# A change to a kernel

A Trainium2 kernel in raw Bass. Each change is traced through the code before it is run; then its result is given, and at the end why.

## The inputs

From the reference program:

~~~python
D_MODEL = 1024
BATCH = 1
SEQ = 512
DEPTH = 1
N_META = 16
EPS = 1e-6
NEG = -1e30
M_HEADS = 8
M_DQK = 64
M_DV = 128
M_CHUNK = 64
A_HEADS = 8
A_NOPE = 128
A_ROPE = 64
A_DV = 128
Q_LORA = 256
KV_LORA = 128
ROPE_THETA = 10000.0
Q_BLOCK = 128
N_EXPERTS = 32
TOP_K = 4
D_FF = 1024
SWIGLU_ALPHA = 1.702
SWIGLU_LIMIT = 7.0
MOE_BLOCK = 128
IN_SIZES = (M_HEADS * M_DQK, M_HEADS * M_DQK, M_HEADS * M_DV, M_HEADS * M_DV,
            2 * M_HEADS, 2 * M_HEADS, Q_LORA, KV_LORA, A_ROPE, 2 * D_MODEL)
D_IN = sum(IN_SIZES)
IN_OFFSETS = tuple(int(s) for s in np.cumsum(IN_SIZES)[:-1])
kernel_name = 'hybrid_mlstm_mla_moe_encoder'
_drawn_inputs = setup_inputs
def setup_inputs(seed: int = 0) -> dict:
    key = jax.random.key(seed)
    ks = jax.random.split(key, 22)
    f32 = jnp.float32
    def nrm(k, shape, scale):
        return jax.random.normal(k, shape, f32) * scale
    def gain(k, shape):
        return 1.0 + 0.02 * jax.random.normal(k, shape, f32)
    f_bias = jnp.linspace(3.0, 6.0, M_HEADS, dtype=f32)[None, None, :]
    return {
        'x': nrm(ks[0], (BATCH, SEQ, D_MODEL), 1.0),
        'meta_tokens': nrm(ks[1], (N_META, D_MODEL), 1.0),
        'norm_mix': gain(ks[2], (DEPTH, D_MODEL)),
        'w_in': nrm(ks[3], (DEPTH, D_MODEL, D_IN), D_MODEL ** -0.5),
        'm_b_i': nrm(ks[4], (DEPTH, 2, M_HEADS), 0.1),
        'm_b_f': f_bias + nrm(ks[5], (DEPTH, 2, M_HEADS), 0.1),
        'm_norm': gain(ks[6], (DEPTH, M_HEADS, M_DV)),
        'w_m_proj': nrm(ks[7], (DEPTH, M_HEADS * M_DV, D_MODEL), (M_HEADS * M_DV) ** -0.5),
        'a_w_uq': nrm(ks[8], (DEPTH, Q_LORA, A_HEADS, A_NOPE + A_ROPE), Q_LORA ** -0.5),
        'a_w_ukv': nrm(ks[9], (DEPTH, KV_LORA, A_HEADS, A_NOPE + A_DV), KV_LORA ** -0.5),
        'a_norm_q': gain(ks[10], (DEPTH, Q_LORA)),
        'a_norm_kv': gain(ks[11], (DEPTH, KV_LORA)),
        'w_a_proj': nrm(ks[12], (DEPTH, A_HEADS * A_DV, D_MODEL), (A_HEADS * A_DV) ** -0.5),
        'w_out': nrm(ks[13], (DEPTH, D_MODEL, D_MODEL), D_MODEL ** -0.5),
        'norm_ffn': gain(ks[14], (DEPTH, D_MODEL)),
        'w_router': nrm(ks[15], (DEPTH, D_MODEL, N_EXPERTS), D_MODEL ** -0.5),
        'b_router': nrm(ks[16], (DEPTH, N_EXPERTS), 0.01),
        'w1': nrm(ks[17], (DEPTH, N_EXPERTS, D_MODEL, 2 * D_FF), D_MODEL ** -0.5),
        'b1': nrm(ks[18], (DEPTH, N_EXPERTS, 2 * D_FF), 0.01),
        'w2': nrm(ks[19], (DEPTH, N_EXPERTS, D_FF, D_MODEL), D_FF ** -0.5),
        'b2': nrm(ks[20], (DEPTH, N_EXPERTS, D_MODEL), 0.01),
        'norm_final': gain(ks[21], (D_MODEL,)),
    }
def setup_inputs(seed=0):
    import zlib
    import numpy as np
    out = dict(_drawn_inputs(seed))
    spreads = {}
    factors = {'m_b_i': 22.425,
     'a_norm_q': 5.521,
     'a_norm_kv': 4.253,
     'b1': 21.918,
     'b2': 25.136,
     'norm_final': 7.527,
     'm_norm': 6.429,
     'norm_ffn': 2.782,
     'b_router': 3.472}
    for name, (base, spread) in spreads.items():
        noise = np.random.default_rng([zlib.crc32(name.encode()), seed]).standard_normal(out[name].shape)
        drawn = base * np.exp(spread * noise) if base else spread * noise
        out[name] = __import__('jax').numpy.asarray(drawn.astype(out[name].dtype))
    for name, factor in factors.items():
        out[name] = (out[name] * factor).astype(out[name].dtype)
    return out
~~~

## The kernel

This version passes the check below. Parts that the changes do not touch are left out, as marked.

~~~python
import numpy as np
from contextlib import ExitStack
import concourse.bass as bass
from concourse import mybir
F32 = mybir.dt.float32
BF16 = mybir.dt.bfloat16
I32 = mybir.dt.int32
ALU = mybir.AluOpType
ACT = mybir.ActivationFunctionType
AX = mybir.AxisListType
P = 128
D = 1024
KT = D // P
T = 512
META = 16
MT = T // P
TK = T + META
H = 8
PAIRS = H // 2
DQK, DV = 64, 128
NOPE, ROPE, ADV = 128, 64, 128
QL, KVL = 256, 128
E = 32
TOPK = 4
FF = 1024
BANK = 512
SLOT = 2048
SLOTS = 12
NEG = -1e30
EPS = 1e-6
C_Q, C_K, C_V, C_O = 0, 512, 1024, 2048
C_IF, C_CQ, C_CKV, C_KR, C_G = 3072, 3104, 3360, 3488, 3552
C_MISC = C_G - C_IF
CAP = 96
TT = CAP // 32
QR = D // 4
NQ = 18
MAXOVER = T * TOPK // (CAP + 1)
OVW = 24
SPARE = CAP
ROUND = 12582912.0
AT_H, AT_END = MT + 1, 2 * MT + 1
ACT_ML, DVE_ML, DVE_AT, DVE_MX = 24, 41, 27, 1
K_ID, K_ONE, K_MF, K_MB, K_US, K_IO, K_EPS, K_HALF, K_QTR, K_SEL, K_KNO, K_END = 0, 128, 256, 384, 512, 640, 672, 673, 674, 676, 708, 836
def constant_tables():
# ... lines 46 to 63 left out
    rope = np.stack([np.tile(cos, (4, 1)), np.concatenate([-sin, sin, -sin, sin])], 1)
    dim = np.arange(ROPE)
    row, other = 32 * (dim // 16) + H + dim % 16, (dim + half) % ROPE
    rope_k = np.zeros((P, 2, TK), np.float32)
    rope_k[row, 0] = cos[dim % half]
    rope_k[row, 1] = np.where(dim < half, 1, -1)[:, None].astype(np.float32) * sin[dim % half]
    perm = np.zeros((P, 2, P), np.float32)
    for h0 in (0, ROPE):
        perm[row, 0, h0 + dim] = 1
        perm[row, 1, h0 + other] = 1
    pair = np.zeros((P, MT, TOPK, 2), np.float32)
    pair[:, :, :, 0] = (np.arange(P)[:, None] + P * np.arange(MT)[None, :])[:, :, None]
    spare = np.zeros((32, NQ, E, 2), np.float32)
    spare[:, :, :, 0] = T + np.arange(32)[:, None, None] + 32 * (np.arange(NQ) % TT)[None, :, None]
    return {"c_table": c, "c_rope": np.ascontiguousarray(rope), "c_rope_k": rope_k, "c_perm": perm, "c_pair": pair.reshape(P, -1),
            "c_spare": spare.reshape(32, -1)}
class Steps:
    def __init__(self, eng, sem, start=0, per=None):
        self.eng, self.sem, self.start, self.per, self.n = eng, sem, start, per, 0
    def did(self, ins):
        ins.then_inc(self.sem, 1)
        self.n += 1
    def settle(self):
        self.eng.wait_ge(self.sem, self.start + self.n)
    def alone(self, ins):
        self.did(ins)
        self.settle()
    def end(self):
        assert self.per is None or self.per == self.n, (self.per, self.n)
        return self.n
def program(nc, x, meta, norm_mix, w_in, m_b_i, m_b_f, m_norm, w_m_proj, w_uq, w_ukv, a_norm_q,
            a_norm_kv, w_a_proj, w_out, norm_ffn, w_router, b_router, w1, b1, w2, b2, norm_final,
            c_table, c_rope, c_rope_k, c_perm, c_pair, c_spare, out):
    with ExitStack() as ctx:
        build(ctx, nc, x, meta, norm_mix, w_in, m_b_i, m_b_f, m_norm, w_m_proj, w_uq, w_ukv,
              a_norm_q, a_norm_kv, w_a_proj, w_out, norm_ffn, w_router, b_router, w1, b1, w2, b2,
              norm_final, c_table, c_rope, c_rope_k, c_perm, c_pair, c_spare, out)
def build(ctx, nc, x, meta, norm_mix, w_in, m_b_i, m_b_f, m_norm, w_m_proj, w_uq, w_ukv, a_norm_q,
          a_norm_kv, w_a_proj, w_out, norm_ffn, w_router, b_router, w1, b1, w2, b2, norm_final,
          c_table, c_rope, c_rope_k, c_perm, c_pair, c_spare, out):
    def sb(name, cols, dt=F32, rows=P):
        return ctx.enter_context(nc.sbuf_tensor(name, [rows, cols], dt))
    def sem(name):
        return ctx.enter_context(nc.semaphore(name))
    def dram(name, shape, dt):
        return nc.dram_tensor(name, shape, dt, kind="Internal").ap()
    def view(t, at, *dims):
        n = 1
        for d in dims:
            n *= d
        v = t[:, at:at + n]
        if len(dims) == 2:
            v = v.rearrange("p (a b) -> p a b", a=dims[0])
        elif len(dims) == 3:
            v = v.rearrange("p (a b c) -> p a b c", a=dims[0], b=dims[1])
        return v
# ... lines 120 to 122 left out
    before = ct[:, K_US:K_US + P]
# ... lines 124 to 127 left out
    xs = view(x_sb, 0, MT, D)
    ring = sb("ring", SLOTS * SLOT)
    uT_sb = sb("uT_sb", KT * TK)
# ... lines 131 to 143 left out
    def col(*dims):
        n = 1
        for d in dims:
            n *= d
        at_small[0] += n
        assert at_small[0] <= 1800, at_small
        return view(small, at_small[0] - n, *dims)
# ... lines 151 to 166 left out
    PS = ctx.enter_context(nc.psum_tensor("PS", [P, 8, BANK], F32))
# ... lines 168 to 170 left out
    x_tile_in = [sem(f"x_tile_in{m}") for m in range(MT + 1)]
# ... lines 172 to 177 left out
    KA = 280
    pe_misc = sem("pe_misc")
    CKV_DONE, IF_DONE, SUM_KV_DONE, CQ_DONE, KR_DONE, SUM_Q_DONE, GATES_TURNED = range(1, 8)
# ... lines 181 to 208 left out
    tab = view(tabs, 0, TT, E, 2)
# ... lines 210 to 217 left out
    gains_in, wr_in, b1f_in, b1_ready, b1_selected, xt_ready, xt_stored, pe_xt, xtT_ready, pe_lg = map(sem, (
        "gains_in", "wr_in", "b1f_in", "b1_ready", "b1_selected", "xt_ready", "xt_stored", "pe_xt", "xtT_ready", "pe_lg"))
    ex_in, ex_ready, sel_ready, pe_pos, pos_used, xtT0_ready, wrg_ready, rows_ready, table_ready, spare_in, placed, tab_in, idx4_ready = map(sem, (
        "ex_in", "ex_ready", "sel_ready", "pe_pos", "pos_used", "xtT0_ready", "wrg_ready", "rows_ready", "table_ready", "spare_in", "placed", "tab_in", "idx4_ready"))
    g_all_ready, pe_gT, gT_ready, pe_b2, b2_added, acc_in = map(sem, ("g_all_ready", "pe_gT", "gT_ready", "pe_b2", "b2_added", "acc_in"))
    chunk_in = [sem(f"chunk_in{c}") for c in range(SLOTS)]
    xg_in, y_out = [[sem(f"{name}{n}") for n in range(2)] for name in ("xg_in", "y_out")]
    idx_ready, pe_tx, xgT_ready, w1_used, w2_used, pe_hid, hid_used = map(sem, (
        "idx_ready", "pe_tx", "xgT_ready", "w1_used", "w2_used", "pe_hid", "hid_used"))
    g_ready, s_ready, act_ready, pe_ta, actT_ready, pe_y, y_ready = map(sem, (
        "g_ready", "s_ready", "act_ready", "pe_ta", "actT_ready", "pe_y", "y_ready"))
    tabo_in, idx_ov_ready = sem("tabo_in"), sem("idx_ov_ready")
    expert_steps = sem("expert_steps")
    out_ready, out_stored = sem("out_ready"), sem("out_stored")
    def slot(n):
        return n * SLOT
    HALF = TK // 2
    w_misc = view(hm_sb, 0, KT, C_MISC)
    w_if = view(ring, slot(3), KT, P)
    perm = view(ring, slot(3) + KT * P, 2, P)
    un = view(ring, slot(4), 2, D)
    junk = view(ring, slot(5), SLOT)
    meta_sb = view(ring, slot(6), D)
    root = view(ring, slot(7), SLOT)
    zif, g_tmp, lf_hi = (view(mix_sb, (2 + n) * TK, TK) for n in range(3))
    li_row, lf_row, b_row = (view(at_sb, n * TK, TK) for n in range(3))
# ... lines 244 to 248 left out
    ORDER = (0, 1, 2, MT, 3)
    wq_s, wk_s = view(ring, slot(0), KT, P), view(ring, slot(0) + KT * P, KT, P)
    wv_s, wo_s = view(ring, slot(1), KT, 2 * DV), view(ring, slot(2), KT, 2 * DV)
    DEC = 9 * T
    def dec_f(hh, j):
        return view(ring, slot(3) + hh * DEC + j * T, T)
    def dec_b(hh, j):
        return view(ring, slot(3) + hh * DEC + (5 + j) * T, T)
    def diagonal(hh, d):
        at = slot(3) + hh * DEC + d * 5 * T
        return view(ring, at, MT, T + P)[:, :, 0:P]
# ... lines 260 to 289 left out
    wap = w_a_proj.rearrange("(k p) n -> p k n", p=P)
    wop = w_out.rearrange("(k p) n -> p k n", p=P)
    w_r = view(w_r_sb, 0, KT, E)
    gain_f, gain_l = view(at_sb, 0, D), view(at_sb, D, D)
    xt = view(hm_sb, 0, MT, D)
    xtT = [view(uT_sb, n * D, KT, P) for n in range(2)]
    sq_junk = view(uT_sb, KT * T - D, D)
    rt = [view(at_sb, 2 * D + n * MT * E, MT, E) for n in range(16)]
    (lg, gt, eq, eqn, sel, ex, rank, qn_r, drow, tmp_r) = rt[:10]
    selk, prod, prod_g = (view(at_sb, 2 * D + n * MT * E, TOPK, E) for n in range(10, 13))
    ov_cmp, ov_tmp = view(uT_sb, 0, OVW, E), view(uT_sb, D, OVW, E)
    b2_sb = view(low_sb, 1024, D)
    xg = [view(mix_sb, n * TT * QR, TT, QR) for n in range(2)]
    xgT = [view(mix_sb, (2 + n) * TT * QR, KT, CAP) for n in range(2)]
    act_sb = view(mix_sb, 4 * TT * QR, TT, QR)
    actT = view(hm_sb, 0, KT, CAP)
    y_sb = [view(hm_sb, (1 + n) * TT * QR, TT, QR) for n in range(2)]
    s_sb, g_sb = view(hm_sb, 3 * TT * QR, TT, QR), view(hm_sb, 4 * TT * QR, TT, QR)
    l_sb = view(low_sb, 0, TT, QR)
    b1_f = view(low_sb, 0, 2 * FF)
    b1_by = b1_part.rearrange("p (c n) -> p c n", c=2)
    CHUNK_SLOT = [0, 1, 2, 3, 8, 9, 10, 11, 4, 5, 6, 7]
    w1_c = [view(ring, slot(CHUNK_SLOT[c]), 2, FF) for c in range(8)]
    w2_c = [view(ring, slot(CHUNK_SLOT[8 + c]), 2, D) for c in range(4)]
    w1v = w1.rearrange("e (k p) n -> p e k n", p=P)
    w2v = w2.rearrange("e (k p) n -> p e k n", p=P)
    def bank(b):
        return PS[:, b, :]
    def group(pe, out, pairs):
        for n, (w, r) in enumerate(pairs):
            last = nc.tensor.matmul(out, w, r, start=n == 0, stop=n == len(pairs) - 1)
        return last
    def halves(b):
        return PS[:, b:b + 2, 0:HALF]
    def in_two(t):
        return t.rearrange("p (a b) -> p a b", a=2)
    def passed(eng):
        eng.sem_inc(waits_passed, 1)
    def overflow(eng):
        eng.wait_ge(table_ready, 1)
        return eng.value_load(over_i[0:1, 2 * OVW:2 * OVW + 1], min_val=0, max_val=MAXOVER)
    block = ctx.enter_context(nc.Block())
    @block.sync
    def _(sp):
        def load_x(m):
            dst, src = (xs[:, m, :], x[m * P:(m + 1) * P, :]) if m < MT else (meta_sb[0:META, :], meta)
            sp.dma_start(dst, src).then_inc(x_tile_in[m], 16)
        load_x(0)
        sp.dma_start(ct[:, :], c_table).then_inc(const_in, 16)
        load_x(1)
        load_x(MT)
# ... lines 341 to 343 left out
        sp.dma_start(w_misc[:, :, 0:C_CKV - C_IF], win[:, :, C_IF:C_CKV]).then_inc(misc_in, 16)
        sp.dma_start(rope_k, c_rope_k).then_inc(rope_in, 16)
        sp.dma_start(perm, c_perm).then_inc(rope_in, 16)
        def load_ml(i, again):
            if again:
                sp.wait_ge(pe_k, i)
            sp.dma_start(wq_s, win[:, :, bass.ds(i * P + C_Q, P)]).then_inc(ml_w[0], 16)
            sp.dma_start(wk_s, win[:, :, bass.ds(i * P + C_K, P)]).then_inc(ml_w[0], 16)
            if again:
                sp.wait_ge(pe_v, i)
            sp.dma_start(wv_s, win[:, :, bass.ds(i * (2 * DV) + C_V, 2 * DV)]).then_inc(ml_w[1], 16)
            if again:
                sp.wait_ge(pe_o, i * 2)
            sp.dma_start(wo_s, win[:, :, bass.ds(i * (2 * DV) + C_O, 2 * DV)]).then_inc(ml_w[2], 16)
# ... lines 358 to 361 left out
        def load_at(i, again):
            if again:
                sp.wait_ge(pe_av2, i)
            for k in range(2):
                for c, w0, w in ((0, 0, NOPE), (2 * NOPE, NOPE, ROPE)):
                    sp.dma_start(w_q[:, k, c:c + 2 * w].rearrange("p (h n) -> p h n", h=2),
                                 wuq[:, k, bass.ds(i * 2, 2), w0:w0 + w]).then_inc(at_w, 16)
            sp.dma_start(w_kv, wukv[:, bass.ds(i * (2 * (NOPE + ADV)), 2 * (NOPE + ADV))]).then_inc(at_w, 16)
        def load_gates(par, n, src, at, j):
            sp.dma_start(w_f[par][n], src[:, :, bass.ds(j * P + at, P)]).then_inc(gx_w[2 * par + n], 16)
        load_at(0, False)
        sp.wait_ge(decay_ready, 2 * PAIRS)
        sp.dma_start(rope_q, c_rope[:, :, 0:T]).then_inc(rope_in, 16)
        sp.wait_ge(pe_pv, 2 * PAIRS)
        for par in range(2):
# ... lines 377 to 397 left out
        sp.wait_ge(mix_ready, 2 * KT + 1)
        sp.dma_start(gain_f, norm_ffn.partition_broadcast(P)).then_inc(gains_in, 16)
        sp.dma_start(gain_l, norm_final.partition_broadcast(P)).then_inc(gains_in, 16)
        def load_w1(k, e):
            sp.dma_start(w1_c[k].rearrange("p c n -> p (c n)"),
                         w1v[:, bass.ds(e, 1), k, :].rearrange("p e n -> p (e n)")).then_inc(chunk_in[k], 16)
        def load_w2(c, e):
            sp.dma_start(w2_c[c], w2v[:, bass.ds(e, 1), 2 * c:2 * c + 2, :].rearrange("p e k n -> p (e k) n")).then_inc(chunk_in[8 + c], 16)
        def load_up(i, e):
            for k in range(KT):
                if k < KT - 1:
                    sp.wait_ge(w1_used, i * (KT - 1) + (k + 2 - KT))
                else:
                    sp.wait_ge(pe_hid, i)
                load_w1(k, e)
        def load_down(i, e):
            for c in range(4):
                if c < 3:
                    sp.wait_ge(w2_used, i * 3 + (c - 2))
                else:
                    sp.wait_ge(pe_y, i)
                load_w2(c, e)
        for k in range(KT):
            load_w1(k, 0)
        def store_xt(m):
            sp.wait_ge(xt_ready, m + 1)
            sp.dma_start(xt_rows[m * P:(m + 1) * P, :], xt[:, m, :]).then_inc(xt_stored, 16)
        for m in range(MT - 1):
            store_xt(m)
        sp.wait_ge(pe_h, 2 * MT)
        for c in range(4):
            load_w2(c, 0)
        store_xt(MT - 1)
        sp.wait_ge(placed, 16 * MT * TOPK)
        for j in range(2):
            sp.dma_start(tab[32 * j:32 * j + 32].rearrange("p q e v -> p (q e v)"),
                         tab_by[:, 0:TT].rearrange("p q e v -> p (q e v)")).then_inc(tab_in, 16)
        load_up(1, 1)
        with sp.Fori(2, E) as i:
            load_up(i, i)
            load_down(i - 1, i - 1)
        load_down(E - 1, E - 1)
        over = overflow(sp)
        with sp.If(over > 0):
            with sp.Fori(0, over) as n:
                sp.wait_ge(y_out[0], n * 48 + 24 * E)
                expert = sp.value_load(over_i[0:1, bass.ds(n, 1)], min_val=0, max_val=E - 1)
                first = sp.value_load(over_i[0:1, bass.ds(n + OVW, 1)], min_val=0, max_val=NQ - TT)
                for j in range(4):
                    sp.dma_start(tab_ov[32 * j:32 * j + 32], tab_by[:, bass.ds(first, TT), bass.ds(expert, 1), :].rearrange("p q e v -> p q (e v)")).then_inc(tabo_in, 16)
                load_up(n + E, expert)
                load_down(n + E, expert)
        sp.wait_ge(y_out[0], over * 48 + 24 * E)
        sp.wait_ge(y_out[1], 24 * E)
        for m in range(MT):
            sp.dma_start(xs[:, m, :], acc_rows[m * P:(m + 1) * P, :]).then_inc(x_tile_in[m], 16)
        for m in range(MT):
            sp.wait_ge(out_ready, m + 1)
            sp.dma_start(out[m * P:(m + 1) * P, :], xt[:, m, :]).then_inc(out_stored, 16)
        sp.wait_ge(out_stored, 16 * MT)
    @block.gpsimd
    def _(pool):
        st = Steps(pool, pool_steps)
        with nc.allow_non_contiguous_dma(reason="small vectors turned to columns"):
            pool.dma_start(g_q, a_norm_q.rearrange("(k p) -> p k", p=P)).then_inc(small_in, 16)
            pool.dma_start(g_kv, a_norm_kv.rearrange("(k p) -> p k", p=P)).then_inc(small_in, 16)
# ... lines 464 to 484 left out
        for rows in (xt_rows, acc_rows):
            pool.dma_start(rows[T:T + SPARE, :], zeros[0:SPARE, :]).then_inc(spare_zeroed, 16)
        base = st.end()
        nc.gpsimd.memset(v_sb[:, 0:MT, :, DV:DV + 1], 1.0).then_inc(ones_ready, 1)
# ... lines 489 to 492 left out
        with pool.Fori(0, PAIRS) as i:
            st = Steps(pool, pool_steps, i * 2 + base, 2)
            for hh in range(2):
                for d in range(2):
                    src = m_dram[bass.ds(i * 2 + (32 * d + hh), 1), :]
                    pool.dma_start(m_bc[:, hh, d, :], src.partition_broadcast(P)).then_inc(ml_m, 16)
            for hh in range(2):
                pool.wait_ge(hss_ready, i * 2 + (hh + 1))
# ... lines 501 to 517 left out
        st = Steps(pool, pool_steps, base_p)
        pool.dma_start(pair.rearrange("p m k v -> p (m k v)"), c_pair).then_inc(wr_in, 16)
        pool.dma_start(w_r, w_router.rearrange("(k p) n -> p k n", p=P)).then_inc(wr_in, 16)
        pool.dma_start(b_r, b_router.partition_broadcast(P)).then_inc(wr_in, 16)
        with nc.allow_non_contiguous_dma(reason="a small vector turned to columns"):
            pool.dma_start(g_ffn, norm_ffn.rearrange("(k p) -> p k", p=P)).then_inc(wr_in, 16)
        pool.wait_ge(wr_in, 64)
        nc.gpsimd.tensor_tensor(w_r, w_r, g_ffn.unsqueeze(2).broadcast_to([P, KT, E]), ALU.mult).then_inc(wrg_ready, 1)
        pool.dma_start(tab_by.rearrange("p q e v -> p (q e v)"), c_spare).then_inc(spare_in, 16)
        pool.wait_ge(ao_ready, H + 1)
        pool.dma_start(b1_f[0:E, :], b1).then_inc(b1f_in, 16)
# ... lines 529 to 537 left out
        def root_h(m):
            pool.wait_ge(sumsq_x, AT_H + m + 1)
            st.alone(nc.gpsimd.tensor_scalar(rstd[:, m:m + 1], ss[:, m:m + 1], 1.0 / D, EPS, ALU.mult, ALU.add))
            nc.gpsimd.tensor_tensor(rstd[:, m:m + 1], rstd[:, m:m + 1], half_col, ALU.pow).then_inc(rstd_ready, 1)
        def place(m):
            pool.wait_ge(rows_ready, m + 1)
            for k in range(TOPK):
                n = m * TOPK + k
                pool.indirect_dma_start(out=tab_dram, out_offset=bass.IndirectOffsetOnAxis(ap=drow_i[:, n:n + 1], axis=0),
                                        in_=pair[:, m, k, :], in_offset=None).then_inc(placed, 16)
# ... lines 548 to 557 left out
        def gather(n, idx):
            for t in range(TT):
                pool.indirect_dma_start(out=xg[n][:, t, :], out_offset=None, in_=xt_dram,
                                        in_offset=bass.IndirectOffsetOnAxis(ap=idx[t], axis=0)).then_inc(xg_in[n], 16)
        def add_rows(n, idx):
            for t in range(TT):
                pool.indirect_dma_start(out=acc_dram, out_offset=bass.IndirectOffsetOnAxis(ap=idx[:, t:t + 1], axis=0),
                                        in_=y_sb[n][:, t, :], in_offset=None, compute_op=ALU.add).then_inc(y_out[n], 16)
        def gather_expert(n, e, at):
            pool.wait_ge(pe_tx, e * 2 - 2)
            passed(pool)
            nc.gpsimd.tensor_copy(idx_g[n].unsqueeze(2), idx4[:, :, bass.ds(e, 1)]).then_inc(idx_ready, 1)
            pool.wait_ge(idx_ready, at)
            passed(pool)
            gather(n, [idx_g[n][:, t:t + 1] for t in range(TT)])
        def add_expert(n, e, at, again=True):
            pool.wait_ge(y_ready, e + 2)
            if again:
                pool.wait_ge(y_out[1 - n], (e + n) * 24)
            passed(pool)
            nc.gpsimd.tensor_copy(idx_s[n].unsqueeze(2), idx4[:, :, bass.ds(e, 1)]).then_inc(idx_ready, 1)
            pool.wait_ge(idx_ready, at)
            passed(pool)
            add_rows(n, idx_s[n])
# ... lines 582 to 584 left out
            gather(e % 2, [idx4[:, t, e:e + 1] for t in range(TT)])
        for m in range(MT):
            pool.wait_ge(b2_added, 2 * m + 2)
            pool.dma_start(acc_rows[m * P:(m + 1) * P, :], xs[:, m, :]).then_inc(acc_in, 16)
        pool.wait_ge(acc_in, 16 * MT)
        for e in range(2):
            add_expert(e, e, 2 * e + 1, e > 0)
            gather_expert(e, e + 4, 2 * e + 2)
        with pool.Fori(1, E // 2 - 2) as i:
            for n in range(2):
                add_expert(n, i * 2 + n, i * 4 + (1 + 2 * n))
                gather_expert(n, i * 2 + (4 + n), i * 4 + (2 + 2 * n))
        for e in range(E - 4, E):
            add_expert(e % 2, e, e + E - 3)
        over = overflow(pool)
        with pool.If(over > 0):
            with pool.Fori(0, over) as n:
                pool.wait_ge(idx_ov_ready, n + 1)
                pool.wait_ge(y_out[0], n * 48 + 24 * E)
                pool.wait_ge(y_out[1], 24 * E)
                passed(pool)
                gather(0, [idx_ov[:, t:t + 1] for t in range(TT)])
                pool.wait_ge(y_ready, n + (E + 2))
                passed(pool)
                add_rows(0, idx_ov)
        for m in range(MT):
            pool.wait_ge(sumsq_x, AT_END + m + 1)
            st.alone(nc.gpsimd.tensor_scalar(rstd[:, m:m + 1], ss[:, m:m + 1], 1.0 / D, EPS, ALU.mult, ALU.add))
            nc.gpsimd.tensor_tensor(rstd[:, m:m + 1], rstd[:, m:m + 1], half_col, ALU.pow).then_inc(rstd_ready, 1)
    @block.scalar
    def _(act):
        st = Steps(act, act_steps)
        with nc.allow_non_contiguous_dma(reason="a small vector turned to columns"):
            act.dma_start(g_mix, norm_mix.rearrange("(k p) -> p k", p=P)).then_inc(gain_in, 16)
        for n, m in enumerate(ORDER):
            r = P if m < MT else META
            src = xs[:, m, :] if m < MT else meta_sb[0:META, :]
            act.wait_ge(x_tile_in[m], 16)
            act.wait_ge(sumsq_x, n)
            nc.scalar.activation(junk[0:r, 0:D], src, ACT.Square, accum_out=ss[0:r, m:m + 1]).then_inc(sumsq_x, 1)
# ... lines 625 to 684 left out
            def gate_exp(par):
                act.wait_ge(pe_g, i * 4 + (2 * par + 1))
                act.wait_ge(mix_ready, i * 2 + (par + 1))
                nc.scalar.activation(sg[:, par, :], bank(7), ACT.Exp, scale=-1.0).then_inc(gexp_ready, 1)
            def turned_p(m):
                for hh in range(2):
                    act.wait_ge(pe_pt, i * 8 + (2 * m + hh + 1))
                    nc.scalar.copy(prT[hh][:, 0:MT, m * P:(m + 1) * P], bank(4 + hh).rearrange("p (a b) -> p a b", a=MT)).then_inc(ptx_ready, 1)
# ... lines 693 to 712 left out
        def square(m):
            act.wait_ge(h_out, 2 * (m + 1))
            act.wait_ge(sumsq_x, AT_H + m)
            nc.scalar.activation(sq_junk, xs[:, m, :], ACT.Square, accum_out=ss[:, m:m + 1]).then_inc(sumsq_x, 1)
        def turned_h(m):
            act.wait_ge(pe_xt, 2 * m + 2)
            if m >= 2:
                act.wait_ge(pe_lg, m - 1)
            nc.scalar.copy(xtT[m % 2][:, 4:8, :], bank(5).rearrange("p (a b) -> p a b", a=4)).then_inc(xtT_ready, 1)
        def exp_gates(m):
            act.wait_ge(ex_in, m + 1)
            nc.scalar.activation(ex[:, m, :], ex[:, m, :], ACT.Exp).then_inc(ex_ready, 1)
        def turned_gates(m):
            act.wait_ge(pe_gT, m + 1)
            nc.scalar.copy(gT[0:E, m * P:(m + 1) * P], PS[0:E, 7, 0:P]).then_inc(gT_ready, 1)
# ... lines 728 to 742 left out
        def turned_x(e, n):
            for h in range(2):
                act.wait_ge(pe_tx, e * 2 + (h + 1))
                nc.scalar.copy(xgT[n].rearrange("p (j h) (t c) -> p h t j c", h=2, t=TT)[:, h],
                               bank(3 + h)[:, 0:TT * P].rearrange("p (t j c) -> p t j c", t=TT, j=4)).then_inc(xgT_ready, 1)
        def turned_act(e):
            for h in range(2):
                act.wait_ge(pe_ta, e * 2 + (h + 1))
                nc.scalar.copy(actT.rearrange("p (j h) (t c) -> p h t j c", h=2, t=TT)[:, h],
                               bank(6 + h)[:, 0:TT * P].rearrange("p (t j c) -> p t j c", t=TT, j=4)).then_inc(actT_ready, 1)
        def sigmoid(e):
            act.wait_ge(g_ready, e + 1)
            nc.scalar.activation(s_sb, g_sb, ACT.Sigmoid, scale=1.702).then_inc(s_ready, 1)
        def y_rows(e, n, stored):
            act.wait_ge(pe_y, e + 1)
            if stored is not None:
                act.wait_ge(y_out[n], stored)
            nc.scalar.copy(y_sb[n], PS[:, 3:3 + TT, 0:QR]).then_inc(y_ready, 1)
        def select(n, column):
            nc.scalar.copy(b1_sel[n][:, :], column.broadcast_to([P, 32])).then_inc(b1_selected, 1)
# ... lines 763 to 788 left out
        turned_act(E - 1)
        y_rows(E - 1, 1, 24 * E - 48)
        over = overflow(act)
        with act.If(over > 0):
            with act.Fori(0, over) as n:
                act.wait_ge(pe_hid, n + E)
                select(0, ct[:, bass.ds(act.value_load(over_i[0:1, bass.ds(n, 1)], min_val=0, max_val=E - 1) + K_SEL, 1)])
                turned_x(n + E, 0)
                sigmoid(n + E)
                turned_act(n + E)
                y_rows(n + E, 0, n * 48 + 24 * E)
        for m in range(MT):
            act.wait_ge(x_tile_in[m], 32)
            act.wait_ge(sumsq_x, AT_END + m)
            nc.scalar.activation(sq_junk, xs[:, m, :], ACT.Square, accum_out=ss[:, m:m + 1]).then_inc(sumsq_x, 1)
    @block.vector
    def _(dve):
        st = Steps(dve, dve_steps)
        def scale(i, hh):
            dve.wait_ge(hrs_ready, i * 2 + (hh + 1))
            r = hrs[:, hh, :].unsqueeze(2).broadcast_to([P, MT, DV])
            nc.vector.tensor_tensor(h_sb[:, hh], h_sb[:, hh], r, ALU.mult).then_inc(h_ready, 1)
        def gated(i, hh):
            dve.wait_ge(pe_t, i * 2 + (hh + 1))
            nc.vector.scalar_tensor_tensor(hmT[:, bass.ds(i * 2 + hh, 1), :], bank(5 + hh).unsqueeze(1), g_pair[:, hh:hh + 1],
                                           o_sb[:, hh:hh + 1, :], ALU.mult, ALU.mult).then_inc(t_used, 1)
        def turned(n, g):
            m = ORDER[n]
            c, w = (m * P, P) if m < MT else (T, META)
            src = bank(2 * (n % 2) + g)[:, 0:4 * w].rearrange("p (a b) -> p a b", a=4)
            gain = g_mix[:, 4 * g:4 * g + 4].unsqueeze(2).broadcast_to([P, 4, w])
            dve.wait_ge(pe_ut, 2 * n + g + 1)
            nc.vector.tensor_tensor(uT[:, 4 * g:4 * g + 4, c:c + w], src, gain, ALU.mult).then_inc(ut_ready, 1)
        for n, m in enumerate(ORDER):
            r = P if m < MT else META
            src = xs[:, m, :] if m < MT else meta_sb[0:META, :]
            dve.wait_ge(rstd_ready, n + 1)
            dve.wait_ge(x_tile_in[m], 16)
            if n >= 2:
                dve.wait_ge(pe_ut, 2 * (n - 1))
# ... lines 829 to 851 left out
        for row, src, p0 in ((li_row, zif, 0), (lf_row, lf_hi, 64)):
# ... lines 853 to 861 left out
        def natural(nat, row):
            st.did(nc.vector.tensor_copy(nat[0:32, :], row[0:32, :]))
            st.did(nc.vector.memset(nat[32:64, 0:META], 0.0))
            st.did(nc.vector.tensor_copy(nat[32:64, META:TK], row[32:64, 0:T][:, ::-1]))
# ... lines 866 to 936 left out
            def output_gate(hh):
                dve.wait_ge(oexp_ready, i * 2 + (hh + 1))
                st.alone(nc.vector.tensor_scalar(o_sb[:, hh, :], o_sb[:, hh, :], 1.0, None, ALU.add))
                nc.vector.reciprocal(o_sb[:, hh, :], o_sb[:, hh, :]).then_inc(o_used, 1)
# ... lines 941 to 983 left out
            def gate_root(par, c0, c1):
                if c0 == 0:
                    dve.wait_ge(gexp_ready, i * 2 + (par + 1))
                    st.alone(nc.vector.tensor_scalar(sg[:, par, :], sg[:, par, :], 1.0, None, ALU.add))
                st.did(nc.vector.reciprocal(sg[:, par, c0:c1], sg[:, par, c0:c1]))
            def gate_mix(par):
                dve.wait_ge(pe_g, i * 4 + (2 * par + 2))
                st.settle()
                nc.vector.tensor_tensor(mixT[:, bass.ds(i * 2 + par, 1), :], bank(7).unsqueeze(1), sg[:, par:par + 1, :], ALU.mult).then_inc(mix_ready, 1)
# ... lines 993 to 1030 left out
        V = nc.vector
        def add_h(m, c):
            dve.wait_ge(pe_h, 2 * m + c + 1)
            xo = xs[:, m, c * BANK:(c + 1) * BANK]
            V.tensor_tensor(xo, xo, bank(2 * (m % 2) + c), ALU.add).then_inc(h_out, 1)
        def turned_h(m):
            dve.wait_ge(pe_xt, 2 * m + 1)
            V.tensor_copy(xtT[m % 2][:, 0:4, :], bank(4).rearrange("p (a b) -> p a b", a=4)).then_inc(xtT0_ready, 1)
        def normed(m):
            dve.wait_ge(rstd_ready, AT_H + m + 1)
            dve.wait_ge(gains_in, 32)
            V.scalar_tensor_tensor(xt[:, m, :], xs[:, m, :], rstd[:, m:m + 1], gain_f, ALU.mult, ALU.mult).then_inc(xt_ready, 1)
        def choose(m):
            dve.wait_ge(rstd_ready, AT_H + m + 1)
# ... lines 1045 to 1070 left out
        def slots_of(m):
            dve.wait_ge(pe_pos, m + 1)
            pos, q = PS[:, 6, E:2 * E], qn_r[:, m, :]
            st.alone(V.tensor_scalar(q, pos, 1.0 / 32, -15.5 / 32, ALU.mult, ALU.add))
            st.alone(V.tensor_scalar(q, q, ROUND, -ROUND, ALU.add, ALU.add))
            st.alone(V.scalar_tensor_tensor(drow[:, m, :], q, float(E - 32 * NQ * E), expert_no, ALU.mult, ALU.add))
            V.scalar_tensor_tensor(drow[:, m, :], pos, float(NQ * E), drow[:, m, :], ALU.mult, ALU.add).then_inc(pos_used, 1)
            dve.wait_ge(pos_used, m + 1)
            st.alone(V.tensor_tensor(prod, selk, drow[:, m, :].unsqueeze(1).broadcast_to([P, TOPK, E]), ALU.mult))
            st.alone(V.tensor_reduce(drow_f[:, m, :], prod, AX.X, ALU.add))
            V.tensor_copy(drow_by[:, m, :], drow_f[:, m, :]).then_inc(rows_ready, 1)
        def add_b2(m, c):
            dve.wait_ge(pe_b2, 2 * m + c + 1)
            xo = xs[:, m, c * BANK:(c + 1) * BANK]
            V.tensor_tensor(xo, xo, bank(7), ALU.add).then_inc(b2_added, 1)
        st.did(V.memset(tmp_r, 0.0))
        dve.wait_ge(wr_in, 80)
# ... lines 1088 to 1103 left out
        last = MT - 1
# ... lines 1105 to 1114 left out
        dve.wait_ge(tab_in, 64)
        V.tensor_scalar(idx4, tab[:, :, :, 0], 4.0, ct[:, K_QTR:K_QTR + 1], ALU.mult, ALU.add).then_inc(idx4_ready, 1)
        st.alone(V.tensor_scalar(n_over, cnt, 1.0 / CAP, -(1.0 + (CAP - 1) / 2) / CAP, ALU.mult, ALU.add))
        st.alone(V.tensor_scalar(n_over, n_over, ROUND, -ROUND, ALU.add, ALU.add))
# ... lines 1119 to 1130 left out
        st.settle()
        V.tensor_copy(over_i[:, 2 * OVW:2 * OVW + 1], cum_over[:, E - 1:E]).then_inc(table_ready, 1)
        def activate(e, gates):
            st = Steps(dve, expert_steps, e)
            dve.wait_ge(pe_hid, e + 1)
            V.tensor_scalar(g_sb, PS[:, 0:TT, 0:QR], 7.0, None, ALU.min).then_inc(g_ready, 1)
            V.tensor_scalar(l_sb, PS[:, 0:TT, QR:2 * QR], -7.0, 7.0, ALU.max, ALU.min).then_inc(hid_used, 1)
            dve.wait_ge(hid_used, e + 1)
            dve.wait_ge(g_ready, e + 1)
            st.alone(V.scalar_tensor_tensor(l_sb, l_sb, 1.0, g_sb, ALU.add, ALU.mult))
            dve.wait_ge(s_ready, e + 1)
            for t in range(TT):
                V.scalar_tensor_tensor(act_sb[:, t, :], l_sb[:, t, :], gates(t), s_sb[:, t, :], ALU.mult, ALU.mult).then_inc(act_ready, 1)
            dve.wait_ge(act_ready, e * TT + TT)
        activate(0, lambda t: tab[:, t, 0, 1:2])
        with dve.Fori(1, E) as i:
            activate(i, lambda t: tab[:, t, bass.ds(i, 1), 1])
        over = overflow(dve)
        with dve.If(over > 0):
            with dve.Fori(0, over) as n:
                dve.wait_ge(tabo_in, n * 64 + 64)
                V.tensor_scalar(idx_ov, tab_ov[:, :, 0], 4.0, ct[:, K_QTR:K_QTR + 1], ALU.mult, ALU.add).then_inc(idx_ov_ready, 1)
                activate(n + E, lambda t: tab_ov[:, t, 1:2])
        for m in range(MT):
            dve.wait_ge(rstd_ready, AT_END + m + 1)
            V.scalar_tensor_tensor(xt[:, m, :], xs[:, m, :], rstd[:, m:m + 1], gain_l, ALU.mult, ALU.mult).then_inc(out_ready, 1)
    @block.tensor
    def _(pe):
        pe.wait_ge(const_in, 16)
        def turn_u(n):
            r = P if ORDER[n] < MT else META
            pe.wait_ge(un_ready, n + 1)
            for g in range(2):
                if n >= 2:
                    pe.wait_ge(ut_ready, 2 * (n - 2) + g + 1)
                for k in range(4):
                    last = nc.tensor.transpose(bank(2 * (n % 2) + g)[:, k * r:(k + 1) * r], un[0:r, n % 2, (4 * g + k) * P:(4 * g + k + 1) * P], ident[0:r, 0:r])
                last.then_inc(pe_ut, 1)
        def with_u(out, w, c0=0, c1=T):
            return group(pe, out, [(w[:, k], uT[:, k, c0:c1]) for k in range(KT)])
        def up_to(out, w, c0, c1, ks):
            for k in ks:
                last = nc.tensor.matmul(out, w[:, k], uT[:, k, c0:c1], start=k == 0, stop=k == KT - 1)
            return last
# ... lines 1175 to 1202 left out
        def sum_cq():
            pe.wait_ge(sq_ready, 3)
            group(pe, bank(3), [(ones, junk[:, TK + n * T:TK + (n + 1) * T]) for n in range(2)]).then_inc(pe_misc, 1)
        def turn_gates():
            pe.wait_ge(root_ready, 2)
            pe.wait_ge(gates_ready, 2)
            for m in range(MT):
                nc.tensor.transpose(PS[:, 3, m * 40:(m + 1) * 40], a_nat[0:40, META + m * P:META + (m + 1) * P], ident[0:40, 0:40])
                nc.tensor.transpose(PS[:, 3, 200 + m * 40:200 + (m + 1) * 40], em_nat[0:40, META + m * P:META + (m + 1) * P], ident[0:40, 0:40])
            nc.tensor.transpose(PS[:, 3, MT * 40:(MT + 1) * 40], a_rep[0:40, :], ident[0:40, 0:40]).then_inc(pe_misc, 1)
        def turn_h(i):
            pe.wait_ge(pv_used, i * 2 + 2)
            for hh in range(2):
                pe.wait_ge(h_ready, i * 2 + (hh + 1))
                for m in range(MT):
                    last = nc.tensor.transpose(PS[:, 5 + hh, m * P:(m + 1) * P], h_sb[:, hh, m, :], ident)
                last.then_inc(pe_t, 1)
        def scores(i, j):
            if j == MT:
                passed(pe)
            for hh in range(2):
                h0 = DQK * hh
                nc.tensor.matmul(bank(2 * (j % 3) + hh), kT[h0:h0 + DQK, j * P:(j + 1) * P], qT[h0:h0 + DQK, :], start=True, stop=True).then_inc(pe_s, 1)
        def ml_pair(i, before):
            pe.wait_ge(ml_w[0], i * 32 + 32)
# ... lines 1228 to 1288 left out
        def att_start(i):
            pe.wait_ge(at_w, i * 80 + 80)
            pe.wait_ge(ao_ready, i * 2 + 1)
            for hh in range(2):
                last = group(pe, bank(hh), [(w_q[:, k, hh * NOPE:(hh + 1) * NOPE], cqT[:, k, :]) for k in range(2)])
            last.then_inc(pe_aq, 1)
            group(pe, bank(2), [(w_q[:, k, 2 * NOPE:2 * (NOPE + ROPE)], cqT[:, k, :]) for k in range(2)])
            pe.wait_ge(swap_ready, i * 4 + 4)
            group(pe, bank(3), [(w_swap[:, k], cqT[:, k, :]) for k in range(2)]).then_inc(pe_aq, 1)
        def fill(i, par, n, k0, k1):
            if k0 == 0:
                pe.wait_ge(gx_w[2 * par + n], i * 16 + 16)
                if n == 0:
                    pe.wait_ge(mix_ready, i * 2 + (par + 1))
                else:
                    pe.wait_ge(gexp_ready, i * 2 + (par + 1))
            src = (uT[:, :, 0:T], hmT)[n]
            for k in range(k0, k1):
                last = nc.tensor.matmul(bank(7), w_f[par][n][:, k], src[:, k, :], start=k == 0, stop=k == KT - 1)
            if k1 == KT:
                last.then_inc(pe_g, 1)
# ... lines 1310 to 1327 left out
            def turn_p(m):
                pe.wait_ge(p_ready, i * 8 + (2 * m + 2))
                if m >= 1:
                    pe.wait_ge(ptx_ready, i * 8 + 2 * m)
                pair = pr[:, 2 * (m % 2):2 * (m % 2) + 2, :].rearrange("p a b -> p (a b)")
                for hh in range(2):
                    for j in range(MT):
                        at = hh * (TK + META) + j * P
                        last = nc.tensor.transpose(PS[:, 4 + hh, j * P:(j + 1) * P], pair[:, at:at + P], ident)
                    if hh == 1:
                        last = nc.tensor.transpose(PS[0:2 * META, 6, m * P:(m + 1) * P], pair[:, T:TK + META], ident)
                    last.then_inc(pe_pt, 1)
# ... lines 1340 to 1382 left out
        def project(m, c, half):
            if half == 0 and m >= 2:
                pe.wait_ge(h_out, 2 * (m - 2) + c + 1)
            for k in range(4 * half, 4 * half + 4):
                last = nc.tensor.matmul(bank(2 * (m % 2) + c), mixT[:, k, m * P:(m + 1) * P], w_o[:, k, c * BANK:(c + 1) * BANK], start=k == 0, stop=k == KT - 1)
            if half == 1:
                last.then_inc(pe_h, 1)
        def turn_h(m):
            pe.wait_ge(h_out, 2 * m + 2)
            for g in range(2):
                for k in range(4):
                    last = nc.tensor.transpose(PS[:, 4 + g, k * P:(k + 1) * P], xs[:, m, (4 * g + k) * P:(4 * g + k + 1) * P], ident)
                last.then_inc(pe_xt, 1)
        def logits(m):
            if m:
                pe.wait_ge(pos_used, m)
            pe.wait_ge(xtT0_ready, m + 1)
            pe.wait_ge(xtT_ready, m + 1)
            group(pe, PS[:, 6, 0:E], [(xtT[m % 2][:, k, :], w_r[:, k, :]) for k in range(KT)]).then_inc(pe_lg, 1)
        def positions(m):
            pe.wait_ge(sel_ready, m + 1)
            if m == MT - 1:
                group(pe, PS[:, 6, 2 * E:3 * E], [(ones, sel[:, n, :]) for n in range(MT)])
            group(pe, PS[:, 6, E:2 * E], [(ones, sel[:, n, :]) for n in range(m)] + [(before, sel[:, m, :])]).then_inc(pe_pos, 1)
        def turn_gates(m):
            pe.wait_ge(g_all_ready, m + 1)
            if m:
                pe.wait_ge(b2_added, 2 * m)
            nc.tensor.transpose(PS[0:E, 7, 0:P], ex[:, m, :], ident).then_inc(pe_gT, 1)
        def bias2(m, c):
            pe.wait_ge(gT_ready, m + 1)
            if c:
                pe.wait_ge(b2_added, 2 * m + 1)
            nc.tensor.matmul(bank(7), gT[0:E, m * P:(m + 1) * P], b2_sb[0:E, c * BANK:(c + 1) * BANK], start=True, stop=True).then_inc(pe_b2, 1)
        pe.wait_ge(wr_in, 80)
        pe.wait_ge(wrg_ready, 1)
# ... lines 1419 to 1435 left out
        last = MT - 1
# ... lines 1437 to 1445 left out
        def turn_x(e, n, gathers):
            pe.wait_ge(xg_in[n], gathers)
            for h in range(2):
                for t in range(TT):
                    last = nc.tensor.transpose(PS[:, 3 + h, t * P:(t + 1) * P], xg[n][:, t, h * P:(h + 1) * P], ident)
                last.then_inc(pe_tx, 1)
        def turn_act(e):
            pe.wait_ge(act_ready, e * TT + TT)
            for h in range(2):
                for t in range(TT):
                    last = nc.tensor.transpose(PS[:, 6 + h, t * P:(t + 1) * P], act_sb[:, t, h * P:(h + 1) * P], ident)
                last.then_inc(pe_ta, 1)
        def up_start(e, n):
            pe.wait_ge(xgT_ready, e * 2 + 2)
            pe.wait_ge(b1_selected, e + 1)
            passed(pe)
            for t in range(TT):
                for j in range(4):
                    nc.tensor.matmul(PS[32 * j:32 * j + 32, t, :].rearrange("p (c n) -> p c n", c=2), b1_sel[n][:, :],
                                     b1_by[:, :, j * QR:(j + 1) * QR], start=True, stop=False)
        def up(e, n, k):
            pe.wait_ge(chunk_in[k], e * 16 + 16)
            for t in range(TT):
                for j in range(4):
                    last = nc.tensor.matmul(PS[32 * j:32 * j + 32, t, :].rearrange("p (c n) -> p c n", c=2), xgT[n][:, k, 32 * t:32 * t + 32],
                                            w1_c[k][:, :, j * QR:(j + 1) * QR], start=False, stop=k == KT - 1)
            last.then_inc(pe_hid if k == KT - 1 else w1_used, 1)
        def down(e):
            pe.wait_ge(actT_ready, e * 2 + 2)
            pe.wait_ge(y_ready, e + 1)
            for k in range(KT):
                if k % 2 == 0:
                    pe.wait_ge(chunk_in[8 + k // 2], e * 16 + 16)
                for t in range(TT):
                    for j in range(4):
                        last = nc.tensor.matmul(PS[32 * j:32 * j + 32, 3 + t, 0:QR], actT[:, k, 32 * t:32 * t + 32],
                                                w2_c[k // 2][:, k % 2, j * QR:(j + 1) * QR], start=k == 0, stop=k == KT - 1)
                if k % 2 == 1:
                    last.then_inc(pe_y if k == KT - 1 else w2_used, 1)
        TURN = 4
        def step(e, n, gathers):
            pe.wait_ge(hid_used, e)
            up_start(e, n)
            for k in range(KT):
                if k == TURN:
                    turn_act(e - 1)
                    if gathers is not None:
                        pe.wait_ge(y_ready, e)
                        turn_x(e + 1, 1 - n, gathers)
                up(e, n, k)
# ... lines 1496 to 1514 left out
        down(E - 1)
        over = overflow(pe)
        with pe.If(over > 0):
            with pe.Fori(0, over) as n:
                pe.wait_ge(y_ready, n + (E + 1))
                pe.wait_ge(hid_used, n + E)
                turn_x(n + E, 0, n * 48 + (24 * E + 48))
                up_start(n + E, 0)
                for k in range(KT):
                    up(n + E, 0, k)
                turn_act(n + E)
                down(n + E)
_CORE = ["norm_mix", "w_in", "m_b_i", "m_b_f", "m_norm", "w_m_proj", "a_w_uq", "a_w_ukv", "a_norm_q",
         "a_norm_kv", "w_a_proj", "w_out", "norm_ffn", "w_router", "b_router", "w1", "b1", "w2", "b2"]
def kernel(**inputs):
    import concourse.bacc as bacc
    from concourse.bass_utils import run_bass_kernel_spmd
    nc = bacc.Bacc("TRN2", target_bir_lowering=False, num_devices=1)
    arrays = {"x": np.ascontiguousarray(inputs["x"])[0], "meta_tokens": np.ascontiguousarray(inputs["meta_tokens"])}
    for name in _CORE:
        arrays[name] = np.ascontiguousarray(inputs[name])[0]
    arrays["norm_final"] = np.ascontiguousarray(inputs["norm_final"])
    arrays.update(constant_tables())
    args = [nc.dram_tensor(f"in_{n}", a.shape, mybir.dt.from_np(a.dtype), kind="ExternalInput").ap() for n, a in arrays.items()]
    out = nc.dram_tensor("out_dram", (T, D), F32, kind="ExternalOutput").ap()
    program(nc, *args, out)
    r = run_bass_kernel_spmd(nc, [{f"in_{n}": a for n, a in arrays.items()}], core_ids=[0])
    return r.results[0]["out_dram"].reshape(1, T, D)
~~~

## The check

Each version is built for the chip and then run in the instruction-level simulator with its race detector on. The run must end, and the outputs must be finite and agree with the reference within bounds. A version can fail by a data race, a semaphore race, a deadlock, NaN or inf, wrong values, a read of memory that it has not written, or a refusal by the build. The simulator fills memory that was never written with NaN and refuses most reads of bytes that still belong to an earlier tile.

## Change 1, to the kernel above

~~~diff
--- before.py
+++ after.py
@@ -76,7 +76,8 @@
     spare = np.zeros((32, NQ, E, 2), np.float32)
     spare[:, :, :, 0] = T + np.arange(32)[:, None, None] + 32 * (np.arange(NQ) % TT)[None, :, None]
     return {"c_table": c, "c_rope": np.ascontiguousarray(rope), "c_rope_k": rope_k, "c_perm": perm, "c_pair": pair.reshape(P, -1),
-            "c_spare": spare.reshape(32, -1)}
+            "c_spare": spare.reshape(32, -1),
+            "c_token": np.arange(T, dtype=np.float32)}
 class Steps:
     def __init__(self, eng, sem, start=0, per=None):
         self.eng, self.sem, self.start, self.per, self.n = eng, sem, start, per, 0
@@ -93,14 +94,14 @@
         return self.n
 def program(nc, x, meta, norm_mix, w_in, m_b_i, m_b_f, m_norm, w_m_proj, w_uq, w_ukv, a_norm_q,
             a_norm_kv, w_a_proj, w_out, norm_ffn, w_router, b_router, w1, b1, w2, b2, norm_final,
-            c_table, c_rope, c_rope_k, c_perm, c_pair, c_spare, out):
+            c_table, c_rope, c_rope_k, c_perm, c_pair, c_spare, c_token, out):
     with ExitStack() as ctx:
         build(ctx, nc, x, meta, norm_mix, w_in, m_b_i, m_b_f, m_norm, w_m_proj, w_uq, w_ukv,
               a_norm_q, a_norm_kv, w_a_proj, w_out, norm_ffn, w_router, b_router, w1, b1, w2, b2,
-              norm_final, c_table, c_rope, c_rope_k, c_perm, c_pair, c_spare, out)
+              norm_final, c_table, c_rope, c_rope_k, c_perm, c_pair, c_spare, c_token, out)
 def build(ctx, nc, x, meta, norm_mix, w_in, m_b_i, m_b_f, m_norm, w_m_proj, w_uq, w_ukv, a_norm_q,
           a_norm_kv, w_a_proj, w_out, norm_ffn, w_router, b_router, w1, b1, w2, b2, norm_final,
-          c_table, c_rope, c_rope_k, c_perm, c_pair, c_spare, out):
+          c_table, c_rope, c_rope_k, c_perm, c_pair, c_spare, c_token, out):
     def sb(name, cols, dt=F32, rows=P):
         return ctx.enter_context(nc.sbuf_tensor(name, [rows, cols], dt))
     def sem(name):
@@ -228,6 +229,7 @@
         "g_ready", "s_ready", "act_ready", "pe_ta", "actT_ready", "pe_y", "y_ready"))
     tabo_in, idx_ov_ready = sem("tabo_in"), sem("idx_ov_ready")
     expert_steps = sem("expert_steps")
+    token_in, mine_ready, pe_last, last_added = map(sem, ("token_in", "mine_ready", "pe_last", "last_added"))
     out_ready, out_stored = sem("out_ready"), sem("out_stored")
     def slot(n):
         return n * SLOT
@@ -299,6 +301,7 @@
     selk, prod, prod_g = (view(at_sb, 2 * D + n * MT * E, TOPK, E) for n in range(10, 13))
     ov_cmp, ov_tmp = view(uT_sb, 0, OVW, E), view(uT_sb, D, OVW, E)
     b2_sb = view(low_sb, 1024, D)
+    token_no, mine = view(uT_sb, 0, T), view(uT_sb, T, TT, T)
     xg = [view(mix_sb, n * TT * QR, TT, QR) for n in range(2)]
     xgT = [view(mix_sb, (2 + n) * TT * QR, KT, CAP) for n in range(2)]
     act_sb = view(mix_sb, 4 * TT * QR, TT, QR)
@@ -432,6 +435,8 @@
         for j in range(2):
             sp.dma_start(tab[32 * j:32 * j + 32].rearrange("p q e v -> p (q e v)"),
                          tab_by[:, 0:TT].rearrange("p q e v -> p (q e v)")).then_inc(tab_in, 16)
+        sp.wait_ge(table_ready, 1)
+        sp.dma_start(token_no, c_token.partition_broadcast(P)).then_inc(token_in, 16)
         load_up(1, 1)
         with sp.Fori(2, E) as i:
             load_up(i, i)
@@ -448,7 +453,7 @@
                 load_up(n + E, expert)
                 load_down(n + E, expert)
         sp.wait_ge(y_out[0], over * 48 + 24 * E)
-        sp.wait_ge(y_out[1], 24 * E)
+        sp.wait_ge(y_out[1], 24 * E - 48)
         for m in range(MT):
             sp.dma_start(xs[:, m, :], acc_rows[m * P:(m + 1) * P, :]).then_inc(x_tile_in[m], 16)
         for m in range(MT):
@@ -594,14 +599,14 @@
             for n in range(2):
                 add_expert(n, i * 2 + n, i * 4 + (1 + 2 * n))
                 gather_expert(n, i * 2 + (4 + n), i * 4 + (2 + 2 * n))
-        for e in range(E - 4, E):
+        for e in range(E - 4, E - 1):
             add_expert(e % 2, e, e + E - 3)
         over = overflow(pool)
         with pool.If(over > 0):
             with pool.Fori(0, over) as n:
                 pool.wait_ge(idx_ov_ready, n + 1)
                 pool.wait_ge(y_out[0], n * 48 + 24 * E)
-                pool.wait_ge(y_out[1], 24 * E)
+                pool.wait_ge(y_out[1], 24 * E - 48)
                 passed(pool)
                 gather(0, [idx_ov[:, t:t + 1] for t in range(TT)])
                 pool.wait_ge(y_ready, n + (E + 2))
@@ -798,7 +803,7 @@
                 turned_act(n + E)
                 y_rows(n + E, 0, n * 48 + 24 * E)
         for m in range(MT):
-            act.wait_ge(x_tile_in[m], 32)
+            act.wait_ge(last_added, m + 1)
             act.wait_ge(sumsq_x, AT_END + m)
             nc.scalar.activation(sq_junk, xs[:, m, :], ACT.Square, accum_out=ss[:, m:m + 1]).then_inc(sumsq_x, 1)
     @block.vector
@@ -1145,13 +1150,25 @@
         activate(0, lambda t: tab[:, t, 0, 1:2])
         with dve.Fori(1, E) as i:
             activate(i, lambda t: tab[:, t, bass.ds(i, 1), 1])
+        dve.wait_ge(token_in, 16)
+        for t in range(TT):
+            V.tensor_scalar(mine[:, t, :], token_no, tab[:, t, E - 1, 0:1], None, ALU.is_equal).then_inc(mine_ready, 1)
         over = overflow(dve)
         with dve.If(over > 0):
             with dve.Fori(0, over) as n:
                 dve.wait_ge(tabo_in, n * 64 + 64)
                 V.tensor_scalar(idx_ov, tab_ov[:, :, 0], 4.0, ct[:, K_QTR:K_QTR + 1], ALU.mult, ALU.add).then_inc(idx_ov_ready, 1)
                 activate(n + E, lambda t: tab_ov[:, t, 1:2])
+        def add_last(m):
+            dve.wait_ge(x_tile_in[m], 32)
+            dve.wait_ge(pe_last, 4 * (m // 2) + 4)
+            xo = xs[:, m, :].rearrange("p (j n) -> p j n", j=4)
+            rows = PS[:, 4 * (m // 2):4 * (m // 2) + 4, (m % 2) * QR:(m % 2 + 1) * QR]
+            V.tensor_tensor(xo, xo, rows, ALU.add).then_inc(last_added, 1)
+        add_last(0)
         for m in range(MT):
+            if m < MT - 1:
+                add_last(m + 1)
             dve.wait_ge(rstd_ready, AT_END + m + 1)
             V.scalar_tensor_tensor(xt[:, m, :], xs[:, m, :], rstd[:, m:m + 1], gain_l, ALU.mult, ALU.mult).then_inc(out_ready, 1)
     @block.tensor
@@ -1524,6 +1541,17 @@
                     up(n + E, 0, k)
                 turn_act(n + E)
                 down(n + E)
+        pe.wait_ge(mine_ready, TT)
+        pe.wait_ge(y_ready, over + (E + 1))
+        passed(pe)
+        for m in range(MT):
+            for t in range(TT):
+                for j in range(4):
+                    r = slice(32 * j, 32 * j + 32)
+                    last = nc.tensor.matmul(PS[:, 4 * (m // 2) + j, (m % 2) * QR:(m % 2 + 1) * QR], mine[r, t, m * P:(m + 1) * P], y_sb[1][r, t, :],
+                                            start=t == 0, stop=t == TT - 1)
+                    if m % 2 == 1 and t == TT - 1:
+                        last.then_inc(pe_last, 1)
 _CORE = ["norm_mix", "w_in", "m_b_i", "m_b_f", "m_norm", "w_m_proj", "a_w_uq", "a_w_ukv", "a_norm_q",
          "a_norm_kv", "w_a_proj", "w_out", "norm_ffn", "w_router", "b_router", "w1", "b1", "w2", "b2"]
 def kernel(**inputs):
~~~

### Trace

1. Inventory, in diff order.
 - `constant_tables` gains `c_token`, a 512-entry float32 ramp. `program` and `build` take it before `out`.
 - Four semaphores: `token_in`, `mine_ready`, `pe_last`, `last_added`.
 - Views: `token_no` = `uT_sb` columns 0..511; `mine` = columns 512..2047.
 - SP: wait on `table_ready`, then a broadcast DMA; the `y_out[1]` wait drops by 48.
 - Pool: the loop ends at expert 30; the overflow wait drops by 48.
 - ACT: the final squares wait on `last_added`.
 - DVE: three `is_equal` ops and `add_last`.
 - PE: 48 matmuls over all eight banks after the overflow block.

2. Argument plumbing. `arrays.update(constant_tables())` keeps dict order, so `c_token` comes after `c_spare` and before `out`, matching the signatures. It is 1-D, like `norm_final`, whose `partition_broadcast(P)` already fills a `[P, D]` view. The destination here is `[P, 512]`, so shapes agree.

3. Is `uT_sb` 0..511 free when the token DMA lands? Printed users of that range are `xtT[0]` (0..1023) and `ov_cmp` (0..767). DVE raises `table_ready` after `st.settle()`, following its overflow arithmetic. The PE reads of `xtT` feed the logits that selection and counts need, so they precede it too. SP waits for `table_ready` before issuing. `mine` is written only after `activate(31)`; `ov_tmp` (1024..1791) and `xtT` are dead by then. `sq_junk` is columns 3072..4095, apart from both. The left-out view definitions cannot be checked, but `ov_cmp` already claimed the sensitive columns.

4. Can the early SP wait deadlock? `table_ready` needs `tab_in` 64, of which SP's two DMAs are issued just before; the other two DMAs are left out. Nothing printed on the way to it needs expert 1's weights, and expert 0's chunks are already issued. DVE raises it before `activate(0)`. No cycle appears.

5. What does `mine` hold? `idx4 = tab*4 + K_QTR`, so `tab[..., 0]` is a token number, replicated in four partition quarters j. `y_sb[1][32j+r, t, :]` is column quarter j of slot 32t+r. Comparison gives 1 at that token. Spare entries are at least 512 while the ramp stops at 511, so they give zero rows. The scalar `tab[:, t, 31, 0:1]` is `[P, 1]` SBUF, the form `activate` already uses. `mine_ready` reaches 3 = `TT`.

6. Matmul legality and flags. K = 32 at partitions 0, 32, 64, 96, M = 128, N = 256. The Trainium skill's tensor engine page permits row slices at those four starts. Does any pair of row tiles share a bank? Output bank is `4 * (m // 2) + j`: j=0 uses banks 0 and 4, j=3 uses 3 and 7. Each row tile keeps to its own banks, avoiding the collision between row tiles. For bank 0: m=0, t=0 starts, t=1,2 accumulate in columns 0..255; then m=1, t=0 clears the bank's bits and writes columns 256..511. The skill's PSUM page says `first_mm` clears bits and not data, and m=0's group is already closed. Its sums survive. m=2,3 repeat this in banks 4..7.

7. Are all eight banks evacuated before these writes? PE waits `y_ready >= over + 33`. Existing code has `down(e)` waiting `e + 1` and `add_expert` waiting `e + 2`, so one initial increment is counted; expert 31 makes it 33 and each overflow round adds one. Reaching it means `y_rows` has finished with banks 3..5. `down` waited for `actT_ready`, covering banks 6 and 7. `turn_act` waited for `act_ready`, which follows DVE's waited reads of banks 0..2. With over = 2 the value is 35, reached by the second round. A register expression outside the If is also what SP uses for `y_out[0]`.

8. Is `y_sb[1]` still expert 31's? Overflow uses only `y_sb[0]`. `y_rows(E - 1, 1, 24 * E - 48)` waits 720, which is 15 scatters (1,3,...,29) times 48. Expert 29's DMA has finished reading by then.

9. Removed pool work. Final `y_out[1]` is 720 and both lowered waits ask 720. Expert 30 waits `y_out[1]` at (30+0)*24 = 720. `y_out[0]` reaches 16*48 = 768 = `24 * E`. The dropped `add_expert(31)` also carried a `y_ready` wait of 33 and an `idx_ready` wait. Could the overflow `gather(0, ...)` now overwrite `xg[0]` too early? Its last reader is `turn_x(30)`; pool waited `y_ready` 32 for expert 30's rows, and `idx_ov_ready` also follows `activate(31)`. Ordered. No printed pool wait uses `idx_ready` afterwards.

10. SP may now reload `xs` while expert 31 still computes. The last readers of `xs` are the `acc_rows` stores, waited by `acc_in` before any scatter, hence before `y_out`. DRAM adds for experts 0..30 and overflow are covered by 720 and `over * 48 + 768`. `xs` is not touched by printed expert code, so the early reload has no competitor.

11. Final additions. `pe_last` gains four at m=1, t=2 and four at m=3, t=2. `add_last(0)` and `(1)` wait 4; `(2)` and `(3)` wait 8. While DVE reads banks 0..3, PE writes 4..7. Both shapes are `[P, 4, 256]`, and only one input is PSUM. `x_tile_in[m]` at 32 guarantees the reload.

12. `xt` shares `hm_sb` with `y_sb[1]` (columns 1536..2303). Could DVE overwrite it while PE reads? Trip m=0 writes `xt` columns 0..1023 after `pe_last` 4: no overlap with `y_sb[1]`, and `actT` is finished. Trip m=1 runs `add_last(2)` first, waiting 8, then writes 1024..2047. Every matmul has completed. m=2 (2048..3071) and m=3 follow. `y_sb[0]` DMA reads finished before the reload that `x_tile_in` reports.

13. The statistic chain: `last_added` m+1 orders ACT's square after the add; pool's `rstd_ready` then reaches DVE, whose normalisation is ordered behind its own add. `add_last(m + 1)` ahead of the rstd wait needs no output of trip m. At m=3 none is issued, total four. No cycle.

14. Weighing. No fault follows from printed lines. The riskiest access is PE reading `y_sb[1]` while `xt` reuses `hm_sb`; `dve.wait_ge(pe_last, 4 * (m // 2) + 4)` in `add_last(2)`, ahead of `xt[:, 1, :]`, closes it. Residual doubt lies in left-out views and the builder's handling of row tile 96. The forecast is a pass.

Verdict before the run: it passes the check (chance of passing: 86 in 100).

### Result

The version passed the check. It also gave the right result on a Trainium2 chip.

## Why change 1 passed

A near version failed with a data race:

~~~text
PsumBankConflict: PSUM bank conflict (core 0): PE WRITE(PS) and the earlier PE WRITE(PS) both use PSUM bank 0, partitions 0-31, and nothing orders them: the earlier instruction is PE instruction #8396 and engine PE is only synchronized with PE instructions through #8395. PSUM collision: two Tensor Engine matmuls from different row tiles (stationary operands at SBUF partitions 0 and 32, tiling mode 32x128) write the same PSUM bank quadrant (partitions 0-127 and 0-127) without ordering. The PE array runs different row tiles of one tiling mode concurrently; on trn2 this is NRT error 1004 (PSUM_COLLISION) at 4 or more fp32 columns per matmul and silently wrong sums at 1-2 columns.
[cut]
~~~

From that version to this one:

~~~diff
--- before.py
+++ after.py
@@ -1162,6 +1162,8 @@
         def add_last(m):
             dve.wait_ge(x_tile_in[m], 32)
-            dve.wait_ge(pe_last, m + 1)
-            V.tensor_tensor(xs[:, m, :], xs[:, m, :], PS[:, 2 * m:2 * m + 2, :].rearrange("p a b -> p (a b)"), ALU.add).then_inc(last_added, 1)
+            dve.wait_ge(pe_last, 4 * (m // 2) + 4)
+            xo = xs[:, m, :].rearrange("p (j n) -> p j n", j=4)
+            rows = PS[:, 4 * (m // 2):4 * (m // 2) + 4, (m % 2) * QR:(m % 2 + 1) * QR]
+            V.tensor_tensor(xo, xo, rows, ALU.add).then_inc(last_added, 1)
         add_last(0)
         for m in range(MT):
@@ -1547,7 +1549,8 @@
                 for j in range(4):
                     r = slice(32 * j, 32 * j + 32)
-                    last = nc.tensor.matmul(PS[:, 2 * m + j // 2, (j % 2) * QR:(j % 2 + 1) * QR], mine[r, t, m * P:(m + 1) * P], y_sb[1][r, t, :],
+                    last = nc.tensor.matmul(PS[:, 4 * (m // 2) + j, (m % 2) * QR:(m % 2 + 1) * QR], mine[r, t, m * P:(m + 1) * P], y_sb[1][r, t, :],
                                             start=t == 0, stop=t == TT - 1)
-            last.then_inc(pe_last, 1)
+                    if m % 2 == 1 and t == TT - 1:
+                        last.then_inc(pe_last, 1)
 _CORE = ["norm_mix", "w_in", "m_b_i", "m_b_f", "m_norm", "w_m_proj", "a_w_uq", "a_w_ukv", "a_norm_q",
          "a_norm_kv", "w_a_proj", "w_out", "norm_ffn", "w_router", "b_router", "w1", "b1", "w2", "b2"]
~~~

The final matmuls take their operands from four 32-row slices, `r = slice(32 * j, 32 * j + 32)`, so j = 0..3 are four row tiles. The easiest place to break is the output bank.

The near version wrote `PS[:, 2 * m + j // 2, ...]`. At m = 0, j = 0 and j = 1 both hit bank 0, from start partitions 0 and 32. The message names bank 0 and those two partitions; the pair is likely the t = 0 matmuls of j = 0 and j = 1. Disjoint columns do not help.

The rule comes from the message and from the Trainium skill's PSUM page: different row tiles of one tiling mode may not write one bank × quadrant at the same time, and PE program order does not separate them.

This version writes `4 * (m // 2) + j`. Banks 0 and 4 see only j = 0, and banks 3 and 7 only j = 3. Two values of m share a bank, but from the same row tile, and m = 0's group is closed before m = 1's `start` clears bits, not data.

The reader follows: `add_last` takes four banks' 256-column halves and waits `4 * (m // 2) + 4`, so banks 0..3 are complete before the read while PE moves on to 4..7. The chip run also gave the right result.

The trace in hindsight. The forecast was right. Step 6 decided it: it asked whether two row tiles share a bank and found that each keeps to its own. Step 11 tied the counts, 4 and then 8, to the reads.

Step 14 ranks the `y_sb[1]`/`xt` reuse as the riskiest access, while the near run shows that the bank choice in step 6 was the sharper edge; the reuse is closed as step 12 says.

The result settles the doubt over row tile 96 for this kernel. Steps 3 and 4 rested partly on left-out view definitions and on the two unprinted `tab_in` DMAs. The pass shows no race or deadlock there in the runs made.

To carry over. When matmuls read operands from different 32-partition row slices, list the PSUM bank that each slice writes, and check that no two row tiles of one tiling mode share a bank and quadrant without a wait or an explicit drain, even at disjoint columns. Then recount the reader's view and its semaphore values for that layout.
